# A change to a kernel

A Trainium2 kernel in Tile. Each change is traced through the code before it is run; then its result is given, and at the end why.

## The inputs

From the reference program:

~~~python
D_MODEL = 1024
BATCH = 1
SEQ = 512
DEPTH = 1
MIX = D_MODEL // 2
GM_CHUNK = 128
GM_GROUPS = 4
GM_GW = MIX // GM_GROUPS
CONV_WIDTH = 4
LRU_BLOCKS = 8
LRU_BW = MIX // LRU_BLOCKS
LRU_C = 8.0
N_HEADS = 8
HEAD_DIM = MIX // N_HEADS
N_KV = 2
HPG = N_HEADS // N_KV
CMP_LEN = 32
CMP_STRIDE = 16
SLC_LEN = 64
SLC_TOPN = 8
WIN = 512
Q_BLOCK = 128
NSA_Q = N_HEADS * HEAD_DIM
NSA_KV = N_KV * HEAD_DIM
POOL_WINDOWS = (2, 4, 8, 16)
POOL_GROUPS = len(POOL_WINDOWS)
POOL_GW = MIX // POOL_GROUPS
N_BRANCH = 4
N_GROUPS = 4
EXPERTS_PER_GROUP = 4
N_EXPERTS = N_GROUPS * EXPERTS_PER_GROUP
EXPERT_TOPK = 2
D_EXPERT = D_MODEL // 2
EPS = 1e-6
NEG_INF = -1e30
FORCE_SCORE = 1e6
IN_SPLITS = (MIX, MIX, MIX, MIX, NSA_Q, 6 * NSA_KV, 3 * N_HEADS, MIX, N_BRANCH * D_MODEL)
N_IN = sum(IN_SPLITS)
kernel_name = 'hybrid_gated_mixers_hier_moe'
_gather_bg = jax.vmap(jax.vmap(_gather_blocks))
~~~

The reference program's inputs, by name, type and shape:

~~~text
x: float32 [1, 512, 1024]
norm1_g: float32 [1, 1024]
w_in: float32 [1, 1024, 7960]
gm_norm_g: float32 [1, 512]
gm_ws: float32 [1, 4, 128, 128]
gm_b: float32 [1, 4, 128]
conv_w: float32 [1, 4, 512]
conv_b: float32 [1, 512]
lru_wa: float32 [1, 8, 64, 64]
lru_ba: float32 [1, 512]
lru_wx: float32 [1, 8, 64, 64]
lru_bx: float32 [1, 512]
lru_lambda: float32 [1, 512]
cmp_pe: float32 [1, 2, 32, 64]
cmp_w1: float32 [1, 2, 2, 2048, 64]
cmp_w2: float32 [1, 2, 2, 64, 64]
pool_w: float32 [1, 4, 128, 128]
pool_scale: float32 [1, 512]
w_branch: float32 [1, 4, 512, 1024]
w_out: float32 [1, 1024, 1024]
norm2_g: float32 [1, 1024]
router_w_group: float32 [1, 1024, 4]
router_b_group: float32 [1, 4]
router_w_expert: float32 [1, 1024, 16]
router_b_expert: float32 [1, 16]
moe_w_gate: float32 [1, 16, 1024, 512]
moe_w_up: float32 [1, 16, 1024, 512]
moe_w_down: float32 [1, 16, 512, 1024]
final_norm_g: float32 [1024]
~~~

## The kernel

This version passes the check below. Parts that the changes do not touch are left out, as marked.

~~~python
from collections import deque
from contextlib import ExitStack
import concourse.bass as bass
import concourse.tile as tile
from concourse import mybir
from concourse.bass import ds
from concourse._compat import with_exitstack
FT = mybir.dt.float32
FR = mybir.dt.float32r
BF = mybir.dt.bfloat16
I32 = mybir.dt.int32
U32 = mybir.dt.uint32
AF = mybir.ActivationFunctionType
OP = mybir.AluOpType
# ... lines 15 to 24 left out
class Stream:
# ... lines 26 to 28 left out
    def add(self, mm, prep=None, post=None):
        self.todo.append((prep, mm, post))
    def pull(self):
        while self.todo and (self.heavy < self.ahead or not self.todo[0][0]):
            prep, mm, post = self.todo.popleft()
            self.heavy += prep is not None
            self.ready.append((prep() if prep else None, mm, post))
    def step(self):
        if self.run is None:
# ... lines 38 to 41 left out
            self.heavy -= w is not None
# ... lines 43 to 69 left out
def hybrid_layer_kernel(ctx, tc, x, norm1_g, w_in, gm_norm_g, gm_ws, gm_b, conv_w, conv_b, lru_wa,
# ... lines 71 to 75 left out
    V, A, PE, G, S = nc.vector, nc.scalar, nc.tensor, nc.gpsimd, nc.sync
    dbg = dbg or {}
    T, D, KD, NT = 512, 1024, 8, 4
    NE, CAP, FE = 16, 128, 512
# ... lines 80 to 91 left out
    raw = ctx.enter_context(tc.tile_pool(name="raw", bufs=3, side="left"))
# ... lines 93 to 97 left out
    def split(hi, lo, src):
        A.activation(hi, src, AF.Copy)
        return V.tensor_tensor(lo, src, hi.bitcast(FT), op=OP.subtract)
    def mm3(o, w, xx, first, last):
        PE.matmul(o, w[0], xx[0], start=first, stop=False)
        PE.matmul(o, w[0], xx[1], start=False, stop=False)
        PE.matmul(o, w[1], xx[0], start=False, stop=last)
    def pair(shape, pool=None):
# ... lines 106 to 109 left out
        for nm in ("hi", "lo"):
            t = (pool or hl).tile([128, 1024], FR, name=nm)[:, :n]
            r.append(t.rearrange("p (k f) -> p k f", k=shape[1]))
# ... lines 113 to 116 left out
        return ps.tile([128, T], FT, name="at", bufs=4)
    nT = ctx.enter_context(tc.tile_pool(name="nT", bufs=1, side="left"))
    nh = nT.tile([128, KD, T], FR, name="nh")
    nl = nT.tile([128, KD, T], FR, name="nl")
# ... lines 121 to 148 left out
    for i, a in enumerate((conv_b, lru_ba, lru_bx, lru_lambda, pool_scale)):
# ... lines 150 to 156 left out
    ident = const([128, 128], FT, "ident")
    V.tensor_scalar(ident, ii, 0.0, None, op0=OP.is_equal)
# ... lines 159 to 164 left out
    def sumsq(dst, src, junk):
        A.activation(junk, src, AF.Square, accum_out=dst)
# ... lines 167 to 179 left out
    def warm(n):
        for _ in range(n):
            PE.transpose(xt[-2][:, 384:], ident, ident)
# ... lines 183 to 186 left out
    def norm_t(t):
        n = D if t + 1 < NT else D // 2
        V.tensor_scalar(xin[:, t, :n], xin[:, t, :n], rs1[:, t:t + 1], None, op0=OP.mult)
        if n < D:
            A.activation(xin[:, t, n:], xin[:, t, n:], AF.Copy, scale=rs1[:, t:t + 1])
        for k in range(KD):
            PE.transpose(xt[k][:, t * 128:(t + 1) * 128], xin[:, t, k * 128:(k + 1) * 128], ident)
    def norm_k(k):
        A.activation(nh[:, k], xt[k], AF.Copy, scale=g1c[:, k:k + 1])
        V.scalar_tensor_tensor(nl[:, k], xt[k], g1c[:, k:k + 1], nh[:, k].bitcast(FT), op0=OP.mult, op1=OP.subtract)
# ... lines 197 to 209 left out
    slot = const([128, 128], BF, "slot")
    V.memset(const([128, 16], FT, "gap"), 0.0)
    def params():
        p = mmb()
        PE.transpose(p[:64, :64], pe_in, ident[:64, :64])
        PE.transpose(p[:, 64:100], prow, ident[:36, :36])
# ... lines 216 to 218 left out
    def constants():
        V.tensor_scalar(lower, ii, 0.0, None, op0=OP.is_le)
        V.tensor_scalar(upper, ii, 0.0, None, op0=OP.is_gt)
# ... lines 222 to 224 left out
        V.tensor_scalar(cmk, ic, 0.0, NEG, op0=OP.is_lt, op1=OP.mult)
# ... lines 226 to 234 left out
        A.activation(a1, a1, AF.Exp, scale=-1.0)
        V.tensor_scalar(a2, a1, 2.0, None, op0=OP.add)
        V.reciprocal(a2, a2)
        V.tensor_tensor(a1, a1, a2, op=OP.mult)
        V.tensor_tensor(a2, a1, a1, op=OP.mult)
# ... lines 240 to 243 left out
        V.tensor_tensor(a3, a3, a1, op=OP.mult)
        V.tensor_scalar(a1, lam, -1.0, 0.0, op0=OP.mult, op1=OP.max)
        V.scalar_tensor_tensor(a3, a3, 2.0, a1, op0=OP.mult, op1=OP.add)
        V.tensor_scalar(sp, a3, 4.0, None, op0=OP.mult)
# ... lines 248 to 251 left out
    def wtile(pieces):
        hi, lo = pair([128, KD, 128])
        o = 0
        for r, c, w in pieces:
            split(hi[:, :, o:o + w], lo[:, :, o:o + w], r()[:, :, c:c + w])
            o += w
        return hi, lo
    def proj(st, pieces, post, bank):
        def mm(w):
            p = bank()
            for k in range(KD):
                mm3(p, (w[0][:, k], w[1][:, k]), (nh[:, k], nl[:, k]), k == 0, k == KD - 1)
# ... lines 264 to 266 left out
    def proj_tok(st, cols, n, post):
        kk = min(KD, 1024 // n)
        o = []
        def prep(k0):
# ... lines 271 to 273 left out
            for r, c0, w in cols:
                split(hi[:, :kn, c:c + w], lo[:, :kn, c:c + w], r()[:, k0:k0 + kn, c0:c0 + w])
                c += w
            return k0, kn, hi, lo
        def mm(w):
            k0, kn, hi, lo = w
            if not o:
                o.extend(atb() for _ in range(NT))
            for t in range(NT):
                s = slice(t * 128, (t + 1) * 128)
                for k in range(kn):
                    mm3(o[t][:, :n], (nh[:, k0 + k, s], nl[:, k0 + k, s]), (hi[:, k], lo[:, k]),
# ... lines 286 to 291 left out
    def later(c0, n):
        h = []
        def get():
            if not h:
                h.append(load_cols(c0, n))
# ... lines 297 to 300 left out
    def q_post(pr):
        def f(p):
            Q[pr] = t2("qT", 4)
            A.activation(Q[pr], p, AF.Copy)
# ... lines 305 to 307 left out
    PE.transpose(xt[-1][:, 384:384 + KD], g1r, ident[:KD, :KD])
# ... lines 309 to 353 left out
    def v_post(t, p):
        A.activation(ga[:, t], p[:, 256:280], AF.Tanh, scale=0.5)
        if t % 2:
            A.activation(vs[:, t], p[:, :256], AF.Copy)
        else:
            V.tensor_copy(vs[:, t], p[:, :256])
        if t == NT - 1:
            vdone.append(1)
            V.tensor_scalar(ga, ga, 0.5, 0.5, op0=OP.mult, op1=OP.add)
            V.tensor_scalar(ga[:, 0, 0::3], ga[:, 0, 0::3], valid, None, op0=OP.mult)
    def k_split(g, p):
        KH = [wk.tile([128, T], FR, name=f"KH{a}") for a in range(2)]
        KL = [wk.tile([128, T], FR, name=f"KL{a}") for a in range(2)]
        for a in range(2):
            r, o = slice(a * 64, a * 64 + 64), slice(64 - a * 64, 128 - a * 64)
            A.activation(KH[a][r], p[r], AF.Copy)
            A.activation(KH[a][o], p[r], AF.Copy)
# ... lines 371 to 373 left out
    def k1_post(p):
        k1 = t2("k1", 1)
        A.activation(k1, p, AF.Copy)
        KK[1] = k1
    def q_split(pr):
        qs = []
        for h in range(2):
            r_, o_ = slice(h * 64, h * 64 + 64), slice(64 - h * 64, 128 - h * 64)
            q = wk.tile([128, T], FR, name="QS", bufs=2)
            A.activation(q[r_], Q[pr][r_], AF.Copy)
            V.tensor_tensor(q[o_], Q[pr][r_], q[r_].bitcast(FT), op=OP.subtract)
            qs.append(q)
        QS[pr] = qs
    w1 = []
    def hid_mm(_):
# ... lines 389 to 398 left out
    def kvc_mm(_):
# ... lines 400 to 404 left out
    def kvc_post(p):
        for g in range(2):
# ... lines 407 to 409 left out
            for j in range(4):
                A.activation(vcbd[j * 32:j * 32 + 31, g, j // 2, (j % 2) * 64:(j % 2) * 64 + 64],
                             p[:31, 128 + g * 64:128 + g * 64 + 64], AF.Copy)
    pcTs = {}
    def cmp_jobs(g):
        h = {}
        def mm1(_):
# ... lines 417 to 423 left out
        def post1(p):
# ... lines 425 to 431 left out
            A.activation(pc, pc, AF.Exp, scale=0.125)
# ... lines 433 to 438 left out
        def mm2(_):
            p = mmb()
            for i in range(NT):
                PE.transpose(p[:, i * 128:(i + 1) * 128], h["pc"][:, i].rearrange("p h n -> p (h n)"), ident)
            yield 2 * MM
            return p
        def post2(p):
            pcTs[g] = t2("pcT", 2)
            A.activation(pcTs[g], p, AF.Copy)
# ... lines 448 to 459 left out
    def w1_prep():
        for c in range(2):
            w1.append(raw.tile([128, 2048], FT, name="raw").rearrange("p (g l e) -> p g l e", g=2, l=16))
# ... lines 463 to 469 left out
    def proj_v(h):
        o = []
        def prep(q):
            hi, lo = pair([128, 4, 256])
            split(hi, lo, r_v[h]()[:, 4 * q:4 * q + 4])
            return hi, lo
        def mm(q):
            def f(w):
                if not o:
                    o.extend(mmb() for _ in range(2))
                for t in range(NT):
                    s_ = slice(t * 128, (t + 1) * 128)
                    d = o[t // 2][:, (t % 2) * 256:(t % 2) * 256 + 256]
                    for k in range(4):
                        a = (nh[:, 4 * q + k, s_], nl[:, 4 * q + k, s_])
                        b = (w[0][:, k], w[1][:, k])
                        for i, (l, r) in enumerate(((a[0], b[0]), (a[1], b[0]), (a[0], b[1]))):
# ... lines 487 to 491 left out
        def post(o):
            for i in range(2):
                d = y["b"][:, 2 * i:2 * i + 2, h * 256:h * 256 + 256]
                A.activation(d, o[i].rearrange("p (t f) -> p t f", t=2), AF.Copy)
# ... lines 496 to 508 left out
    def u_post(g):
        def f(p):
            A.activation(y["a"][:, g], p, AF.Copy)
# ... lines 512 to 514 left out
    def mix_mm(g):
        def f(_):
# ... lines 517 to 536 left out
    def ws_mm(wsr):
        V.tensor_tensor(wsr, wsr, lower[:, None, :].to_broadcast([128, 4, 128]), op=OP.mult)
        p = mmb()
        for g in range(4):
            PE.transpose(p[:, g * 128:(g + 1) * 128], wsr[:, g], ident)
        yield 2 * MM
        return p
    def ws_post(p):
        A.activation(wsT.rearrange("p g t -> p (g t)"), p, AF.Copy)
# ... lines 546 to 552 left out
    for i, w in enumerate((lru_wa, lru_wx)):
# ... lines 554 to 556 left out
    def xd_post(gi):
        def f(p):
            w = 2 << gi
            X = t2()
            A.activation(X, p, AF.Copy)
# ... lines 562 to 575 left out
    def pool_mm(gi):
        def f(_):
# ... lines 578 to 582 left out
    def pool_post(gi):
        return lambda p: A.activation(y["d"][:, gi], p, AF.Copy, scale=psc[:, gi:gi + 1])
    XC, TH, BB = {}, {}, {}
    def rb_post(c):
        def f(p):
            xc = t2("xc", 4)
            A.activation(xc, p, AF.Identity, bias=cbc[:, c:c + 1], scale=cwc[:, 12 + c:13 + c])
# ... lines 590 to 607 left out
    def lru_mm(c):
        def f(_):
            ps_ = []
            for i in range(2):
                p = mmb()
                PE.matmul(p, wab[:, i, c], XC[c], start=True, stop=True)
                ps_.append(p)
# ... lines 615 to 617 left out
    def lru_post(c):
        def f(ps_):
            th = []
            for i in range(2):
                e = t2()
                A.activation(e, ps_[i], AF.Tanh, bias=hb[:, 4 * i + c:4 * i + c + 1], scale=0.5)
                th.append(e)
            aa = t2("w", 4)
            A.activation(aa, th[0], AF.Exp, bias=spn[:, c:c + 1], scale=spn[:, c:c + 1])
            A.activation(th[0], th[0], AF.Tanh, bias=sp[:, c:c + 1], scale=sp[:, c:c + 1])
            bb, xi = y["b"][:, c], XC[c]
            A.activation(bb, aa, AF.Square)
# ... lines 630 to 637 left out
    def lru_tail():
# ... lines 639 to 643 left out
        scanned.append(1)
# ... lines 645 to 664 left out
    for nm in ORDER.split():
# ... lines 666 to 669 left out
    def att_s(n):
# ... lines 671 to 675 left out
        for h in range(2):
# ... lines 677 to 679 left out
            U[n]["s"].append(s)
    def att_max(n):
# ... lines 682 to 686 left out
        for h in range(2):
            e = t2()
            V.tensor_tensor_reduce(out=e[:, :N], in0=d["s"][h][:, :N], in1=MZ[:, T - N:], op0=OP.add, op1=OP.max,
                                   scale=1.0, scalar=-3e38, accum_out=mx[:, h:h + 1])
            d["P"].append(e)
        V.tensor_scalar(mx, mx, -0.125, None, op0=OP.mult)
        for h in range(2):
            A.activation(d["P"][h][:, :N], d["P"][h][:, :N], AF.Exp, bias=mx[:, h:h + 1], scale=0.125,
                         accum_out=d["sm"][:, h:h + 1])
# ... lines 696 to 704 left out
    def att_t(n):
# ... lines 706 to 708 left out
        for h in range(2):
            p = atb()
            for j in range(i + 1):
                PE.transpose(p[:, j * 128:(j + 1) * 128], d["P"][h][:, j * 128:(j + 1) * 128], ident)
# ... lines 713 to 715 left out
            else:
                A.activation(e[:, :N], p[:, :N], AF.Copy)
            d["PT"].append(e)
# ... lines 719 to 762 left out
    ps = ctx.enter_context(tc.tile_pool(name="ps2", bufs=1, space=PSUM, reuse_waits="tile"))
    def bank(tag="b", bufs=6):
        return ps.tile([128, T], FT, name=tag, bufs=bufs)
    rt = ctx.enter_context(tc.tile_pool(name="rt", bufs=1, side="right", reuse_waits="tile"))
    hl2 = ctx.enter_context(tc.tile_pool(name="hl2", bufs=1, side="right", reuse_waits="tile"))
# ... lines 768 to 771 left out
    x1 = xm.rearrange("p (t d) -> p t d", t=NT)
    mgp = ctx.enter_context(tc.tile_pool(name="mgp", bufs=1, side="right", reuse_waits="tile"))
# ... lines 774 to 778 left out
    def wo_load(hf, q):
        r = raw.tile([128, 2048], FT, name="raw").rearrange("p (k f) -> p k f", k=4)
        S.dma_start(r, w_out[0, q * 512:q * 512 + 512, hf * 512:hf * 512 + 512].rearrange("(k p) f -> p k f", p=128))
        for k in range(0, 4, 2):
            d = slice(4 * q + k, 4 * q + k + 2)
            split(wo[hf][0][:, d], wo[hf][1][:, d], r[:, k:k + 2])
    order = "dbca"
    for bi, b in enumerate(order):
# ... lines 787 to 791 left out
        for c in range(4):
            split(yh[:, c], yl[:, c], y[b][:, c])
        if bi == 3:
            s_y.close()
            wlp = s_wl.enter_context(tc.tile_pool(name="wlp", bufs=1, side="left", reuse_waits="tile"))
            wo.append([wlp.tile([128, KD, 512], FR, name=n) for n in ("woh", "wol")])
            wo.append([nh, nl])
        for dblk in range(2):
# ... lines 800 to 803 left out
            for d2 in range(2):
# ... lines 805 to 808 left out
                split(wbh, wbl, r_wb[:, :, d2 * 256:d2 * 256 + 256])
                for d1 in range(2):
                    dt_ = dblk * 4 + d2 * 2 + d1
                    hi, lo = wtile([(have(r_mg), d1 * 128, 128)])
                    p = bank()
                    for k in range(KD):
                        mm3(p, (hi[:, k], lo[:, k]), (nh[:, k], nl[:, k]), k == 0, k == KD - 1)
                    tg = acp.tile([128, T], FT, name="tg", bufs=2)
                    A.activation(tg, p, AF.Tanh, scale=0.5)
                    p = bank()
# ... lines 819 to 828 left out
                    for t in range(NT if bi == 3 else 0):
                        split(mhl[t][:, 0, dt_], mhl[t][:, 1, dt_], macc[:, dt_, t * 128:t * 128 + 128])
# ... lines 831 to 839 left out
    wb = [[raw.tile([128, 2048], FT, name="raw")] for _ in range(3)] + [[wbx.tile([128, 2048], FT, name="wbx")]]
    def hl_pair(pool):
        return [pool.tile([128, 1024], FT, name=n) for n in ("hi", "lo")]
    wb.append(hl_pair(hl))
    xTb = [v.rearrange("p (k f) -> p k f", k=KD) for v in hl_pair(hl)]
    h2b = hl_pair(hl) + hl_pair(hl2)
    for t in range(NT):
        G.dma_start(x1[:, t], xr[:, t])
# ... lines 848 to 874 left out
    ow = rt.tile([128, NT, 2, NE], FT, name="ow")
# ... lines 876 to 879 left out
    V.memset(rsm.tile([128, 32], FT, name="gap"), 0.0)
    cnt = rt.tile([128, 16], I32, name="cnt")
    cmax = rt.tile([128, 1], I32, name="cmax")
    ws = rt.tile([128, NE], FT, name="ws")
# ... lines 884 to 887 left out
    def wload(ap, h):
# ... lines 889 to 892 left out
        for i, w in enumerate(ws):
# ... lines 894 to 901 left out
    for e in range(NL + 1, NE):
# ... lines 903 to 906 left out
    order += [(moe_w_down, s, h) for h in range(2) for s in (NE - 1, NE - 2)]
    assert len(order) == 6 * NE
    ready, loaded, used = deque(), deque(), [0, set()]
    wreg = {}
    def load(n):
        while nw[0] < min(n, len(order)):
            w, s, h = order[nw[0]]
            i = 2 * nw[0]
            if s >= NF and s not in wreg:
                wreg[s] = S.value_load(cnt[0:1, s:s + 1], min_val=NF, max_val=NE - 1)
            a = w[0, s] if s < NF else w[0, ds(wreg[s], 1)].rearrange("o k f -> (o k) f")
            loaded.extend((i + j, s < NL, v) for j, v in enumerate(wload(a, h)))
# ... lines 919 to 923 left out
    def feed(ahead=2):
        while loaded and len(ready) < ahead:
            i, big, w = loaded.popleft()
            ready.append((i, gsplit(w) if big else w))
# ... lines 928 to 932 left out
    def wo_mm(t, hf):
        p = bank()
        for k in range(KD):
            mm3(p, (mhl[t][:, 0, k], mhl[t][:, 1, k]), (wo[hf][0][:, k], wo[hf][1][:, k]), k == 0, k == KD - 1)
            yield
        xs = x1[:, t, hf * 512:hf * 512 + 512]
        V.scalar_tensor_tensor(xs, p, 0.5, xs, op0=OP.mult, op1=OP.add)
        jk = wop.tile([128, 512], FT, name="jk2", bufs=2)
        sumsq(ss2[:, t, hf:hf + 1], xs, jk)
    XS, MS = {}, {}
    def r_t(t, q):
        p = bank()
        for k in range(4):
            c = (q * 4 + k) * 128
            PE.transpose(p[:, k * 128:(k + 1) * 128], x1[:, t, c:c + 128], ident)
        dst = xTb[t % 2][:, q * 4:q * 4 + 4].rearrange("p k t -> p (k t)")
        A.activation(dst, p, AF.Copy)
    def sm(n, w):
        return rsm.tile([128, w], FT, name=n)
    def r_mm(t):
        p = bank()
# ... lines 954 to 971 left out
        V.tensor_scalar(pen, g16, gi, NEG, op0=OP.not_equal, op1=OP.mult)
# ... lines 973 to 987 left out
    def r_h2(t, behind=None):
        h2 = h2b[t]
        with tc.issue_after(behind) if behind else ExitStack():
            V.scalar_tensor_tensor(h2, x1[:, t], rs2[:, t:t + 1], g2b, op0=OP.mult, op1=OP.mult)
# ... lines 992 to 994 left out
    def r_pos(t):
        OH, ef, lg, g8, e8, o0 = XS[t]
        p = PP[t] = bank()
# ... lines 998 to 1003 left out
    def r_idx(t):
# ... lines 1005 to 1013 left out
        A.activation(e4, lg[:, :4], AF.Exp, bias=ng, accum_out=gs)
        V.tensor_tensor(wd, e8[:, 1:2], e8[:, 0:1], op=OP.subtract)
        A.activation(ed, wd, AF.Exp)
        V.scalar_tensor_tensor(wd, ed, 1.0, gs, op0=OP.add, op1=OP.mult)
# ... lines 1018 to 1021 left out
    x0 = [bank("x0", 2), bank("x0", 2)]
    def disp(t, ks=range(KD)):
        sel, h2 = SEL[t], HH2[t]
        for k in ks:
            PE.matmul(x0[k // 4][:, (k % 4) * 128:(k % 4 + 1) * 128], h2[:, k * 128:(k + 1) * 128], sel, start=t == 0 and k % 4 == 0, stop=t == NT - 1,
                      skip_group_check=True)
    def run(g, n=99):
        for _ in range(n):
# ... lines 1030 to 1038 left out
    for t in range(NT):
# ... lines 1040 to 1045 left out
        wb.append([mgp.tile([128, 2048], FT, name=f"m{t}")])
# ... lines 1047 to 1068 left out
    pcnt = bank()
# ... lines 1070 to 1073 left out
    def x_tile(i, n, dt=FR):
        return ep.tile([128, KD, 128], dt, name=f"X{n}{i}", bufs=1)
    def h_tile(n, dt=FR):
        return ep.tile([128, 4, 128], dt, name=f"H{n}", bufs=1)
    XQ = [[x_tile(i, n) for n in "HL"] for i in range(2)]
    HQ = [h_tile(n) for n in "HL"]
    Ht = [ep.tile([128, FE], FT, name=f"H{i}", bufs=1) for i in range(2)]
    ng, after = [0], []
    def gsplit(w):
        k = 2 * (ng[0] % 4)
        ng[0] += 1
        hi, lo = nh[:, k:k + 2], nl[:, k:k + 2]
        with tc.issue_after(after[0]) if after else ExitStack():
            split(hi.rearrange("p k f -> p (k f)"), lo.rearrange("p k f -> p (k f)"), w)
        return hi, lo
    def xsplit(q, p):
        XH, XL = q
        for i in range(2):
            s = split(XH[:, i * 4:i * 4 + 4].rearrange("p k t -> p (k t)"),
                      XL[:, i * 4:i * 4 + 4].rearrange("p k t -> p (k t)"), p[i])
        return s
    def xt(X, q):
        ps_ = []
        for i in range(2):
            p = bank()
            for k in range(4):
                c = (i * 4 + k) * 128
                PE.transpose(p[:, k * 128:(k + 1) * 128], X[:, c:c + 128], ident)
            ps_.append(p)
# ... lines 1103 to 1107 left out
    def h_tr(H):
        p = bank()
        for k in range(4):
            PE.transpose(p[:, k * 128:(k + 1) * 128], H[:, k * 128:(k + 1) * 128], ident)
        HH, HL = HQ
        split(HH.rearrange("p k t -> p (k t)"), HL.rearrange("p k t -> p (k t)"), p)
        return HH, HL
    def dn_mm(po, hq, g, j):
        for hf in range(2):
            mm3(po[hf], (hq[0][:, j], hq[1][:, j]), (g[0][:, hf], g[1][:, hf]), j == 0, j == 3)
# ... lines 1118 to 1128 left out
    Yt.append(Xt.pop())
# ... lines 1130 to 1133 left out
        at = CB["id"][:, 0, s:s + 1] if s < NL else CB["id"][:, 1, (s - NL) // 2:(s - NL) // 2 + 1]
# ... lines 1135 to 1137 left out
    def places():
# ... lines 1139 to 1142 left out
        for k, d, n in ((key, cnt[:, NF:NL], NL - NF), (nk, cnt[:, NL:], NE - NL)):
# ... lines 1144 to 1148 left out
            v.append(v8)
        KEYS.extend((key, nk, *v))
# ... lines 1151 to 1156 left out
    def place_rows(p):
# ... lines 1158 to 1164 left out
        V.tensor_copy(ws, p[:, :NE])
        V.tensor_copy(fl[:, 0], p[:, 16:32])
        V.tensor_copy(wp[:, :NF], ws[:, :NF])
        for k, v, o, n in ((key, v1, NF, NL - NF), (nk, v2, NL, NE - NL)):
# ... lines 1169 to 1179 left out
        for h in range(2):
            r, c = slice(h * HC, h * HC + HC), slice(NL + 1 - h, NE, 2)
# ... lines 1182 to 1184 left out
    def token_rows():
        key = KEYS[0]
        blk, cap = sm("po", 16), sm("po", 16)
        n = NE - NF
# ... lines 1189 to 1195 left out
        V.tensor_scalar(cap, cap, float(HC), None, op0=OP.add)
        m, mx = sm("pm", 32)[:, :16], sm("gi", 1)
        V.scalar_tensor_tensor(m, cap, -16.0, key, op0=OP.mult, op1=OP.add)
        V.tensor_reduce(mx, m, axis=AX.X, op=OP.max)
        V.tensor_scalar(cmax, mx, 0.0, None, op0=OP.max)
        V.tensor_scalar(m, blk, float(NL), float(CAP - HC), op0=OP.min, op1=OP.mult)
        V.scalar_tensor_tensor(blk, blk, float(HC), m, op0=OP.mult, op1=OP.add)
# ... lines 1203 to 1209 left out
        V.tensor_reduce(rw, tm, axis=AX.X, op=OP.add)
        V.tensor_tensor(ov, pc, rw, op=OP.is_ge)
        V.tensor_tensor(tm, oh, blk[:, None, :].to_broadcast([128, 8, 16]), op=OP.mult)
        V.tensor_reduce(rw, tm, axis=AX.X, op=OP.add)
        V.tensor_tensor(rw, rw, pc, op=OP.add)
        V.tensor_scalar(ef, rw, -1.0, float(NONE), op0=OP.mult, op1=OP.add)
        V.tensor_tensor(ef, ef, ov, op=OP.mult)
        V.tensor_tensor(rw, rw, ef, op=OP.add)
        V.tensor_copy(idx.rearrange("p t c -> p (t c)"), rw)
        V.tensor_scalar(rw, rw, -float(YS), None, op0=OP.add)
    def nextx(e):
        n = e + 1
        if n < NL:
            q[n] = xt(xl[n], XQ[n % 2])
        else:
            d = x_tile(0, "HL"[(n - NL) // 2 % 2], FT)
            for a in range(2):
                p = bank()
                for k in range(4):
                    c = (a * 4 + k) * 128
                    PE.transpose(p[:, k * 128:(k + 1) * 128], xl[n][:, c:c + 128], ident)
                o = d[:, a * 4:a * 4 + 4].rearrange("p k t -> p (k t)")
                (A.activation(o, p, AF.Copy) if a else V.tensor_copy(o, p))
# ... lines 1233 to 1237 left out
        if m < NE:
            xl[m] = x_load(m)
    feed()
    q = {0: XQ[0]}
    after.append(xsplit(q[0], x0).ins)
# ... lines 1243 to 1245 left out
    A.activation(small.tile([128, 1], FT, name="sil"), q[0][0][:, 4, :1].bitcast(FT), AF.Silu)
# ... lines 1247 to 1251 left out
    after.clear()
    pgu, H, hq, Y, YQ = {}, {}, {}, {}, []
    def run_up(k, e, js):
        if js[0] == 0:
            pgu[k] = bank()
        for j in js:
            up_mm(pgu[k], q[e], take(), j)
        if js[-1] == 3 and k == "U":
            V.tensor_tensor(H[e], H[e], pgu[k], op=OP.mult)
        elif js[-1] == 3:
            H[e] = Ht[e % 2]
            A.activation(H[e], pgu[k], AF.Silu)
    def h_half(e, s):
        p = bank()
        for c in range(2):
            PE.transpose(p[:, c * 128:(c + 1) * 128], H[e][:, s * 256 + c * 128:s * 256 + c * 128 + 128], ident)
        o = [v[:, 2 * s:2 * s + 2].rearrange("p k t -> p (k t)") for v in HQ]
        split(o[0], o[1], p[:, :256])
    def up_halves(e):
        g, p, n = [], [bank(), bank()], [0, 0]
        for s, j in ((0, 0), (0, 1), (1, 0), (0, 2), (0, 3), (1, 1), (1, 2), (1, 3)):
            if j == len(g):
                feed(1)
                g.append(ready.popleft()[1])
            up_mm(p[s][:, :256], q[e], [v[:, :, s * 256:s * 256 + 256] for v in g[j]], j)
            n[s] += 1
            feed(min(2, 4 - len(g) + min(n)))
            if j == 3:
                c = slice(s * 256, s * 256 + 256)
                V.tensor_tensor(H[e][:, c], H[e][:, c], p[s][:, :256], op=OP.mult)
            if (s, j) == (1, 2):
                h_half(e, 0)
        hq[e] = HQ
    def run_dn(e, mid=None):
        po = [bank("x0", 2) for _ in range(2)]
        for j in range(4):
            dn_mm(po, hq[e], take(), j)
            if mid and not j:
                mid()
        Y[e] = Yt[e % 3]
        for hf in range(2):
            A.activation(Y[e][:, hf * 512:hf * 512 + 512], po[hf], AF.Copy, scale=(CB[0] if e else ws)[:, e:e + 1])
        G.dma_start(YE[e * CAP:e * CAP + CAP], Y[e])
    def s_up(k, e, js):
        if js[0] == 0:
            pgu[k] = bank()
        p = pgu[k]
        for j in js:
            i, w = raw_piece()
            for k2 in range(2):
                for h in range(2):
                    PE.matmul(p[h * HC:h * HC + HC, :256], q[e][:, 2 * j + k2],
                              w[:, k2 * 512 + h * 256:k2 * 512 + h * 256 + 256], start=j + k2 == 0,
                              stop=j == 3 and k2 == 1, skip_group_check=True)
            done(i)
        if js[-1] == 3 and k == "U":
            V.tensor_tensor(H[e], H[e], p[:, :256], op=OP.mult)
        elif js[-1] == 3:
            H[e] = Ht[e % 2][:, :256]
            A.activation(H[e], p[:, :256], AF.Silu)
    def s_tr(e):
        p = bank()
        for c in range(2):
            PE.transpose(p[:, c * 128:c * 128 + 128], H[e][:, c * 128:c * 128 + 128], ident)
        d = h_tile("HL"[e % 2], FT)[:, :2]
        A.activation(d.rearrange("p k t -> p (k t)"), p[:, :256], AF.Copy)
        hq[e] = [d[:, j % 2, j // 2 * HC:j // 2 * HC + HC] for j in range(4)]
    def pair_dn(i):
        po = [bank("x0", 2) for _ in range(2)]
        feed(8)
        r = [ready.popleft() for _ in range(8)]
        for j in range(4):
            v = [r[j // 2 * 4 + 2 * h + j % 2] for h in range(2)]
            for hf in range(2):
                for h in range(2):
                    PE.matmul(po[hf][h * HC:h * HC + HC], hq[NL + 2 * i + 1 - h][j],
                              v[h][1][:, hf * 512:hf * 512 + 512], start=j == 0, stop=j == 3, skip_group_check=True)
            for k, _ in v:
                done(k)
        YQ[:] = [x_tile(1, n).rearrange("p k f -> p (k f)") for n in "HL"]
        w = CB[1][:, i:i + 1]
        for hf in range(2):
# ... lines 1334 to 1339 stand in the diff
            PT.append(Yt[0].rearrange("p (a t s) -> p a t s", a=2, t=NT))
            WT.append(hl2.tile([128, 1024], FR, name="lo").rearrange("p (a t) -> p a t", a=2))
        d, w, r = PT[0][:, i % 2], WT[0][:, i % 2], sm("g8", 8).rearrange("p (t c) -> p t c", c=2)
        V.tensor_scalar(r, rows, -128.0 * (3 - i), None, op0=OP.add)
        for t in range(NT):
            V.tensor_scalar(d[:, t], slot, r[:, t, 0:1], None, op0=OP.is_equal)
            V.scalar_tensor_tensor(d[:, t], slot, r[:, t, 1:2], d[:, t], op0=OP.is_equal, op1=OP.add)
        p = bank()
        for t in range(NT):
            PE.transpose(p[:, t * 128:(t + 1) * 128], d[:, t], ident)
        A.activation(w, p, AF.Copy)
# ... lines 1351 to 1361 stand in the diff
                G.indirect_dma_start(out=x1[:, t], out_offset=None, in_=YE, compute_op=OP.add,
                                     in_offset=bass.IndirectOffsetOnAxis(ap=idx[:, t, c:c + 1], axis=0),
                                     bounds_check=YS - 1, oob_is_err=False)
    for e in range(NE):
        up, i = run_up if e < NL else s_up, (e - NL) // 2
        up("G", e, range(4) if e < 2 else range(2))
        if e == 0:
            p = bank()
            for k in range(2 * NT):
                PE.matmul(p[:, :32], ph[:, k], tw[:, k], start=k == 0, stop=k == 2 * NT - 1)
            place_rows(p)
            up_halves(0)
            run_dn(0, lambda: h_half(0, 1))
            nextx(0)
            continue
        if e > 1:
            if e <= NL:
                hq[e - 1] = h_tr(H[e - 1])
            else:
                s_tr(e - 1)
            up("G", e, range(2, 4))
        if e < NL or (e - NL) % 2 and e + 1 < NE:
            nextx(e)
        if e == NL - 1:
            token_rows()
        if 1 < e <= NL:
            run_dn(e - 1)
        if e == NL:
            gather()
        if e > NL and (e - NL) % 2 == 0:
            pair_dn(i - 1)
        up("U", e, range(4))
        if e >= NL and (e - NL) % 2:
            wsel = pair_sel(i)
# ... lines 1396 to 1402 stand in the diff
        for h in range(2):
            p = bank()
            for k in range(4):
                PE.matmul(p[:, k * 128:k * 128 + 128], fgc[:, 4 * h + k, None].to_broadcast([128, 128]), ident,
                          start=True, stop=True)
            A.activation(fgb[:, h * 512:h * 512 + 512], p, AF.Copy)
    pair_dn(3)
    FN = {}
    fin = [w[:, h * D:h * D + D] for w in old[1:4] for h in range(2)]
    def norm_s(t):
# ... lines 1413 to 1419 stand in the diff
        V.tensor_scalar(r3, s3[:, 0:1], EPS, s3[:, 1:2], op0=OP.add, op1=OP.add)
        A.activation(r3, r3, AF.Sqrt)
        V.reciprocal(r3, r3)
        FN[t] = r3
    def put(t):
# ... lines 1425 to 1431 stand in the diff
    sq = small.tile([128, 1], FT, name="sq")
# ... lines 1433 to 1438 stand in the diff
            norm_r(t - 1)
        if t > 1:
            put(t - 2)
    put(2)
    norm_r(3)
# ... lines 1444 to 1450 stand in the diff
        HQ[:] = [h_tile(n) for n in "HL"]
        with tc.For_i(0, NE, 1) as e:
            ws = [[wload(w[0, ds(e, 1)].rearrange("o k f -> (o k) f"), h) for h in range(2)]
                  for w in (moe_w_gate, moe_w_up, moe_w_down)]
            for c, t in [(c, t) for c in range(2) for t in range(NT)]:
                X = Xf[t % 2]
                S.dma_start(X, HN[t * 128:t * 128 + 128])
                q_ = xt(X, XQ[t % 2])
                gu = [bank() for _ in range(2)]
                for i in range(2):
                    for j in range(4):
                        up_mm(gu[i], q_, gsplit(ws[i][j // 2][j % 2]), j)
                H_ = Ht[t % 2]
                A.activation(H_, gu[0], AF.Silu)
                V.tensor_tensor(H_, H_, gu[1], op=OP.mult)
                hq_ = h_tr(H_)
                po = [bank("x0", 2) for _ in range(2)]
                for j in range(4):
                    dn_mm(po, hq_, gsplit(ws[2][j // 2][j % 2]), j)
                for hf in range(2):
                    xs = x1[:, t, hf * 512:hf * 512 + 512]
                    V.scalar_tensor_tensor(xs, po[hf], ow[:, t, c, ds(e, 1)], xs, op0=OP.mult, op1=OP.add)
        S.dma_start(fgb, bcast(final_norm_g, D))
        for t in range(NT):
            norm_s(t)
            norm_r(t)
            put(t)
_INS = ['x', 'norm1_g', 'w_in', 'gm_norm_g', 'gm_ws', 'gm_b', 'conv_w', 'conv_b', 'lru_wa', 'lru_ba', 'lru_wx',
        'lru_bx', 'lru_lambda', 'cmp_pe', 'cmp_w1', 'cmp_w2', 'pool_w', 'pool_scale', 'w_branch', 'w_out',
        'norm2_g', 'router_w_group', 'router_b_group', 'router_w_expert', 'router_b_expert', 'moe_w_gate',
        'moe_w_up', 'moe_w_down', 'final_norm_g']
_OUTS = [((1, 512, 1024), 'float32')]
def kernel(**inputs):
    import numpy as _np
    import concourse.bacc as _bacc
    import concourse.tile as _tile
    from concourse import mybir as _mybir
    from concourse.bass_utils import run_bass_kernel_spmd as _run
    nc = _bacc.Bacc("TRN2", target_bir_lowering=False, num_devices=1)
    arrays, args = {}, []
    for name in _INS:
        a = _np.ascontiguousarray(inputs[name])
        arrays[f"in_{name}_dram"] = a
        args.append(nc.dram_tensor(f"in_{name}_dram", a.shape, _mybir.dt.from_np(a.dtype), kind="ExternalInput").ap())
    for i, (shape, dtype) in enumerate(_OUTS):
        dt = _mybir.dt.from_np(_np.dtype(dtype))
        args.append(nc.dram_tensor(f"out_{i}_dram", shape, dt, kind="ExternalOutput").ap())
    with _tile.TileContext(nc) as tc:
        hybrid_layer_kernel(tc, *args)
    r = _run(nc, [arrays], core_ids=[0])
    got = tuple(r.results[0][f"out_{i}_dram"] for i in range(len(_OUTS)))
    return got[0]
~~~

## The check

Each version is built for the chip and then run in the instruction-level simulator with its race detector on. The run must end, and the outputs must be finite and agree with the reference within bounds. A version can fail by a data race, a semaphore race, a deadlock, NaN or inf, wrong values, a read of memory that it has not written, or a refusal by the build. The simulator fills memory that was never written with NaN and refuses most reads of bytes that still belong to an earlier tile. Tile gives a tile its slot at its first write; tiles of one tag take their slots in the order in which the code first writes them, while other ready work may be reordered; a deadlock over slots is found when the kernel is built.

## Change 1, to the kernel above

~~~diff
--- before.py
+++ after.py
@@ -1334,6 +1334,18 @@
             c = slice(hf * 512, hf * 512 + 512)
             A.activation(YQ[0][:, c], po[hf], AF.Copy, scale=w)
             V.scalar_tensor_tensor(YQ[1][:, c], po[hf], w, YQ[0][:, c].bitcast(FT), op0=OP.mult, op1=OP.subtract)
+    XB, XP = [], {}
+    def x1_split():
+        XB.append(WT[0][:, 0, :128])
+        A.activation(XB[0], ident, AF.Copy)
+        XB.extend(v.rearrange("p (t a) f -> p t (a f)", t=NT) for v in (nh, nl))
+        for t in range(NT):
+            split(XB[1][:, t], XB[2][:, t], x1[:, t])
+    def x1_mm(t):
+        XP[t] = [bank() if t + 1 < NT else bank("x0", 2) for _ in range(2)]
+        for hf, p in enumerate(XP[t]):
+            for v in XB[1:]:
+                PE.matmul(p, XB[0], v[:, t, hf * 512:hf * 512 + 512], start=v is XB[1], stop=False)
     PT, WT = [], []
     def pair_sel(i):
         if not i:
@@ -1351,11 +1363,12 @@
         return w
     def back(w, t):
         for hf in range(2):
-            p = bank()
+            p = XP[t][hf] if t in XP else bank()
             c = slice(hf * 512, hf * 512 + 512)
             for j in range(2):
-                PE.matmul(p, w[:, t * 128:(t + 1) * 128], YQ[j][:, c], start=j == 0, stop=j == 1)
-            V.tensor_tensor(x1[:, t, c], x1[:, t, c], p, op=OP.add)
+                PE.matmul(p, w[:, t * 128:(t + 1) * 128], YQ[j][:, c], start=t not in XP and j == 0, stop=j == 1)
+            if t not in XP:
+                V.tensor_tensor(x1[:, t, c], x1[:, t, c], p, op=OP.add)
     def gather():
         for c in range(2):
             for t in range(NT):
@@ -1396,7 +1409,11 @@
         elif e > NL:
             for t in range(NT):
                 back(wsel, t)
+        if e == NE - 2:
+            x1_split()
     s_tr(NE - 1)
+    for t in range(NT - 1):
+        x1_mm(t)
     old = [w[0] for w in (wb[i % len(wb)] for i in range(len(order), len(order) + len(wb))) if len(w) == 1]
     fgb = old[0][:, :D]
     def final_g():
@@ -1413,7 +1430,7 @@
         s3 = small.tile([128, 2], FT, name="s3")
         for h in range(2):
             c = slice(h * 512, h * 512 + 512)
-            A.activation(fin[4 + t % 2][:, c], x1[:, t, c], AF.Square, scale=1.0 / 32, accum_out=s3[:, h:h + 1])
+            A.activation(fin[4 + t % 2][:, c], XP[t][h] if XP else x1[:, t, c], AF.Square, scale=1.0 / 32, accum_out=s3[:, h:h + 1])
         FN[t] = s3
     def norm_r(t):
         s3, r3 = FN[t], small.tile([128, 1], FT, name="r3")
@@ -1425,7 +1442,7 @@
         o = fin[t]
         for h in range(2):
             c = slice(h * 512, h * 512 + 512)
-            V.scalar_tensor_tensor(o[:, c], x1[:, t, c], FN[t], fgb[:, c], op0=OP.mult, op1=OP.mult)
+            V.scalar_tensor_tensor(o[:, c], XP[t][h] if XP else x1[:, t, c], FN[t], fgb[:, c], op0=OP.mult, op1=OP.mult)
             S.dma_start(out[0, t * 128:(t + 1) * 128, c], o[:, c])
     s_man.enter_context(tc.manual_schedule(engines={V.engine}))
     final_g()
@@ -1433,6 +1450,8 @@
     A.activation(sq, fgb[:, :1], AF.Square)
     A.activation(sq, sq, AF.Sqrt)
     for t in range(NT):
+        if t + 1 == NT:
+            x1_mm(t)
         back(wsel, t)
         norm_s(t)
         if t:
@@ -1444,7 +1463,10 @@
     put(3)
     s_man.close()
     many = nc.values_load(cmax[0:1, 0:1], min_val=0, max_val=16 * T)
+    XP.clear()
     with tc.If(many > 0):
+        for t in range(NT):
+            back(wsel, t)
         V.tensor_tensor(ow, ow, ovs[:, :, :, None].to_broadcast([128, NT, 2, NE]), op=OP.mult)
         Xf = hl_pair(hl)
         XQ = [[x_tile(i, n) for n in "HL"] for i in range(2)]
~~~

### Trace

1. The diff, hunk by hunk.
 - After `pair_dn`: new `x1_split` (writes `WT[0][:, 0, :128]`, `nh`, `nl`; reads `ident`, `x1`) and `x1_mm(t)` (two PSUM tiles, tag "b" for t = 0..2, tag "x0" for t = 3, four matmuls).
 - `back`: uses `XP[t][hf]` when present, with start False and no vector add.
 - Expert loop: `x1_split()` at e == NE - 2. After `s_tr(NE - 1)`: `x1_mm` for t = 0, 1, 2.
 - `norm_s` and `put`: read `XP[t][h]` instead of `x1[:, t, c]`.
 - Final loop: `x1_mm(3)` before `back(wsel, 3)`.
 - Fallback: `XP.clear()`, then inside the `If`, `back(wsel, t)` for four t.

2. Constants. `NE = 16`. `pair_dn(3)` after the loop indexes `hq[NL + 2 * i + 1 - h]`, so the last pair is NL+6, NL+7, which must be 14, 15. Hence NL = 8, and NE - 2 = 14 has (e - NL) = 6, an even position.

3. Does the identity in `WT[0][:, 0, :128]` destroy a live selection matrix? `WT[0]` is [128, 2, 512] and `pair_sel(i)` writes slice i % 2. Pair 2 (e = 13) uses slice 0. At e = 14 the loop does `pair_dn(2)`, then `back(wsel, t)` for t = 0..3, and only then `x1_split()`. Those matmuls read slice 0 before the overwrite in program order, and Tile tracks the write-after-read. `pair_sel(3)` at e = 15 writes slice 1. Slice 0 then stays the identity through `x1_mm(3)`. Closed by the placement after the `elif e > NL` loop.

4. Are `nh` and `nl` free at e = 14? Before the fallback, their printed late writer is `gsplit`, used there only for weights marked `s < NL`, and `run_dn(7)` at e = 8 takes the last of those. Shape: [128, 8, 512] viewed "p (t a) f -> p t (a f)" with t = 4, a = 2 gives [128, 4, 1024], matching `x1[:, t]`. Each `v[:, t, hf*512:...]` is 512 wide, one bank. Both operands are FR, as in `mm3`. Legal.

5. Is `x1` complete at the split? `gather()` at e = 8 issues indirect DMAs into `x1[:, t]`, and `back` for pairs 0..2 adds at e = 10, 12, 14. All precede `x1_split` in the code, so the dependencies order them. Pair 3 is the only missing part, and the final `back` accumulates it in PSUM.

6. Accumulation. For each bank: hi with start=True, lo with start=False, then `back` j = 0 with `start=t not in XP and j == 0` = False and j = 1 with stop=True. One group per bank, the full 128 partitions and 512 columns. The Trainium skill's PSUM page says the matmul with first_mm clears the bits over the bank and overwrites, and that later ones add where the bit is set. The sum is hi + lo + two correction products, which is x1 plus the pair's rows. Values are sound if it runs. `V.scalar_tensor_tensor` takes one PSUM tensor input (`XP[t][h]`), with `fgb` in SBUF, so the one-PSUM-input limit holds.

7. Now the PSUM slots. `bank(tag="b", bufs=6)` and `bank("x0", 2)` use 6 + 2 = 8 tiles of [128, 512] fp32, one 2 KiB bank each, which is all of PSUM. After `s_tr(NE - 1)`:
 - x1_mm(0) takes b tiles A0, A1.
 - x1_mm(1) takes b tiles A2, A3.
 - x1_mm(2) takes b tiles A4, A5.
 Each is first written by `PE.matmul(p, XB[0], ...)`. Earlier b tiles (`s_tr`'s `p`, the "U" and "G" accumulators, `pair_sel`'s `p`) all have their readers behind them and are released. So the six writes can proceed, and afterwards all six b slots are held.

8. When are A0..A5 released? A tile's release depends on all of its accessors. A0 = XP[0][0] is accessed by x1_mm(0), back(wsel, 0), norm_s(0) and `put(0)`, the last one being `V.scalar_tensor_tensor(o[:, c], XP[t][h] ..., FN[t], fgb[:, c], ...)`. `put(0)` is called at t = 2 through `put(t - 2)`.

9. Which b tile comes next in code order? `pair_dn(3)` takes `bank("x0", 2)` twice, which is the other tag, so it does not compete. Then comes `final_g()`, called right after `s_man.enter_context(...)` and before the final loop. It does `p = bank()` for h = 0: the seventh live b tile. Question: can it get a slot from one of the six?

10. Test. `final_g`, h = 0: the matmuls into p need a b slot. A0's slot is free only after `put(0)` has read XP[0][0]. That read also takes `fgb[:, 0:512]` as an operand. `fgb[:, 0:512]` is written by `A.activation(fgb[:, h * 512:h * 512 + 512], p, AF.Copy)` in `final_g` h = 0, which reads exactly that p. The circle:
 - p's first matmul waits for the release of a b tile.
 - A0's release waits for `put(0)`.
 - `put(0)` h = 0 waits for the `fgb` first-half write.
 - that write waits for p's matmuls.
 A1..A5 offer no exit: A1 is read by `put(0)` h = 1 with `fgb[:, 512:]`, A2, A3 by `put(1)`, A4, A5 by `put(2)`, and all read `fgb`.

11. Could the order be turned around so that `final_g`'s p is written before x1_mm's tiles? Tiles of one tag are first written in code order, and the six x1_mm tiles precede it. Even if A4, A5 were delayed, the order rule still puts them first. Could the manual schedule help? The one entered right before `final_g()` adds `V.engine`; the slot wait is on a PE write and the fgb copy is on ScalarE. It makes the vector order fixed and opens nothing.

12. Was this harmless before? In the old code, between `s_tr(15)` and `final_g` no b tile stayed live, because `back`'s tiles came after and were read once by the vector add. `final_g` therefore always found slots. The new hold across `final_g` is what this change adds.

13. Remaining places. `x1_mm(3)` takes x0 tiles after `pair_dn(3)`'s `po`, whose readers are the YQ writes; these do not depend on XP[3], so that part closes. The `sq` lines read `fgb[:, :1]` and would stop behind the same wait. In the fallback, `XP.clear()` makes `back` take new b tiles and add pair 3 into `x1`, which still lacks it; YQ and `wsel` are read before the fallback's `x_tile` calls are rewritten. No fault found there.

14. Weighing. Operands, values and buffer reuse all close. The slot cycle holds on every schedule: six b tiles pinned by readers of `fgb`, and `fgb` made through a seventh b tile. The forecast is that the build finds a deadlock over the "b" slots at `final_g`'s first matmul.

Verdict before the run: it deadlocks (chance of passing: 3 in 100).

### Result

The version deadlocked.

~~~text
DeadlockException: Deadlock detected!
Tile b_7477 (needed by I-7478, InstMatmult from kernel.py::1423) is waiting for a slot of tag 'b' (without tag= or offset=, a tile's tag is its name) of pool 'ps2' (bufs=6); all of that tag's slots are held by b_7433, b_7434, b_7439, b_7440, b_7445, b_7446.
If the tiles on a line above must be live at the same time, raise bufs= for their tag or give some of them another tag.
  line 1520, in kernel: with _tile.TileContext(nc) as tc:
~~~

## Trying a fix

Step 10 found this circle. I-7478 at line 1423 is the first matmul into `final_g`'s `p`, tile b_7477; b_7433 to b_7446 are step 7's A0 to A5. `final_g` needs its two transient banks before `x1_mm` pins all six.

~~~diff
--- before.py
+++ after.py
@@ -1413,6 +1413,4 @@
             x1_split()
     s_tr(NE - 1)
-    for t in range(NT - 1):
-        x1_mm(t)
     old = [w[0] for w in (wb[i % len(wb)] for i in range(len(order), len(order) + len(wb))) if len(w) == 1]
     fgb = old[0][:, :D]
@@ -1447,4 +1445,6 @@
     s_man.enter_context(tc.manual_schedule(engines={V.engine}))
     final_g()
+    for t in range(NT - 1):
+        x1_mm(t)
     sq = small.tile([128, 1], FT, name="sq")
     A.activation(sq, fgb[:, :1], AF.Square)
~~~

`final_g` now claims its two b tiles first, and the ScalarE copies release them without `put`. The six held tiles then fit `bufs=6`; no printed main-path line after them asks for tag b, and `x1_mm(3)` uses the two x0 slots freed by `pair_dn(3)`. The manual schedule entered right before `final_g()` adds VectorE's order, while `x1_mm` is TensorE work. The remaining risk is a fault behind the deadlock, in the open accumulation groups or in the `back` calls inside the `If`. Chance of passing: 85 in 100.

The patched version deadlocked.

~~~text
DeadlockException: Deadlock detected!
Tile XH1_7612 (needed by I-7616, BassTileLoopBlock from kernel.py::1474) is waiting for a slot of tag 'XH1' (without tag= or offset=, a tile's tag is its name) of pool 'ep' (bufs=1); all of that tag's slots are held by XH1_7451.
If the tiles on a line above must be live at the same time, raise bufs= for their tag or give some of them another tag.
  line 1520, in kernel: with _tile.TileContext(nc) as tc:
~~~

### A second try, on top of the first

The first cause was right: the wait on tag b is gone, and a second fault shows that it hid. Line 1474 is the fallback's `For_i`, block I-7616. It needs XH1_7612, the first tile of `XQ[1]`, in the single `XH1` slot. XH1_7451 is `YQ[0]` from `pair_dn(3)`, which `back` now reads inside the `If`. That new read is the trigger. The tile was made outside, and the `If` is scheduled as one unit, so its release likely comes only after the `If`, which cannot end before the loop gets the slot. `YQ[1]` and `XL1` repeat the pattern. The loop has to leave both tags alone. Using the pair `XH0`, `XL0` for every t does so without new space and keeps `back` in the fallback.

~~~diff
--- before.py
+++ after.py
@@ -1470,5 +1470,5 @@
         V.tensor_tensor(ow, ow, ovs[:, :, :, None].to_broadcast([128, NT, 2, NE]), op=OP.mult)
         Xf = hl_pair(hl)
-        XQ = [[x_tile(i, n) for n in "HL"] for i in range(2)]
+        XQ = [[x_tile(0, n) for n in "HL"]] * 2
         HQ[:] = [h_tile(n) for n in "HL"]
         with tc.For_i(0, NE, 1) as e:
~~~

No tile first written inside the `If` now asks for `XH1` or `XL1`, so `YQ` may live until the `If` ends. The last printed readers of the previous `XH0` and `XL0` holders are `s_up` calls outside. Successive t share one pair, and Tile makes each `xsplit` wait for the earlier matmuls that read it. No space is added. The risk is another outer tile held the same way in left-out code, or a value fault still unseen. Chance of passing: 83 in 100.

The patched version passed the check.

The patch passed; it was not run on a chip. It cures both slot waits. The second run tested the `final_g` move alone, but no run tested `XL1` apart from `XH1`. "The loop has to leave both tags alone" is too strong: calling `back` before the `If` would also end the `YQ` reads outside. The patch gives up `x1_mm` ahead of `pair_dn(3)` in code and the fallback's alternating pairs. The late release was guessed.

## Why change 1 failed

The given slot rule decides the first fault: tiles of one tag are first written in code order, so once the holders fill the tag's `bufs`, a tile of that tag that a reader of every holder waits for cannot come after them. It can come before them or take another tag, or `bufs` can grow.

The second fault has a similar rule. A tile first written outside an `If` and read inside it keeps its slot while the `If` runs, so a new tile of the same tag inside cannot have a `bufs=1` slot. The runs fit this; it is not printed as a rule. Before the change, every `back` call stood before the `If`, so the `YQ` slots could be free when the fallback's `XQ` asked for them.

On a chip. The build stops while the instructions are being ordered, so no program exists and nothing reaches a chip.

The trace in hindsight. Steps 7 to 10 decided the first fault, and step 11 closed the escape through reordering. Step 13's "No fault found there" is false: it checked that `YQ` is read before the fallback rewrites the slot, but not whether the slot can be released inside the `If`. The first patch exposed that wait. Step 14's "buffer reuse all close" falls with it. The pass of the patched version supports the values on the path that ran; nothing printed shows whether the `If` was taken, so it may say nothing of the fallback's values. Step 4 rested partly on left-out lines, since only the printed writers of `nh` and `nl` were examined.

To carry over. When a change keeps tiles live until a later reader, count them against the tag's `bufs` and look for any tile of that tag, first written after them, that the later reader waits for, directly or through other tiles. When the later reader stands inside an `If`, also look for a new tile of the same tag inside that block.
